# First full version: a four-block fused SGU, short-convolution and PLE trunk in raw Bass, with hand-written semaphores and split float32r matmuls

A Trainium2 kernel in raw Bass, reviewed for correctness before it was run.

## The reference

~~~python
import jax, jax.numpy as jnp
from jax import lax
import numpy as np
D_MODEL = 1024
BATCH = 1
SEQ = 2048
DEPTH = 1
MIX_WIDTH = D_MODEL
WIDTH_A = MIX_WIDTH // 2
WIDTH_B = MIX_WIDTH - WIDTH_A
HEADS_A = 4
HEAD_DIM_A = WIDTH_A // HEADS_A
GROUPS_B = 4
CHUNK = 128
CONV_K = 3
PLE_DIM = 256
EPS = 1e-6
SPLITS = [WIDTH_A, WIDTH_A, WIDTH_A, WIDTH_B, WIDTH_B, WIDTH_B, WIDTH_B]
PROJ_WIDTH = sum(SPLITS)
kernel_name = "hybrid_sgu_shortconv_ple_trunk"
def rmsnorm(x, g):
    xf = x.astype(jnp.float32)
    y = xf * lax.rsqrt(jnp.mean(xf * xf, axis=-1, keepdims=True) + EPS)
    return (y * g.astype(jnp.float32)).astype(x.dtype)
def layernorm(x, g, b):
    xf = x.astype(jnp.float32)
    mu = jnp.mean(xf, axis=-1, keepdims=True)
    xc = xf - mu
    var = jnp.mean(xc * xc, axis=-1, keepdims=True)
    y = xc * lax.rsqrt(var + EPS)
    return (y * g.astype(jnp.float32) + b.astype(jnp.float32)).astype(x.dtype)
def spatial_gating(u, v, ln_g, ln_b, w_s, b_s):
    bsz, s_len, _ = v.shape
    n_chunks = s_len // CHUNK
    v = layernorm(v, ln_g, ln_b)
    vh = v.reshape(bsz, n_chunks, CHUNK, HEADS_A, HEAD_DIM_A)
    mask = jnp.tril(jnp.ones((CHUNK, CHUNK), dtype=w_s.dtype))
    ws = w_s * mask[None]
    mixed = jnp.einsum('hts,bnshd->bnthd', ws, vh)
    mixed = mixed + jnp.transpose(b_s)[None, None, :, :, None]
    return u * mixed.reshape(bsz, s_len, WIDTH_A)
def gated_short_conv(h, gate_b, gate_c, conv_w):
    s_len = h.shape[1]
    xc = gate_c * h
    xp = jnp.pad(xc, ((0, 0), (CONV_K - 1, 0), (0, 0)))
    y = xp[:, 0:s_len] * conv_w[:, 0]
    for k in range(1, CONV_K):
        y = y + xp[:, k:k + s_len] * conv_w[:, k]
    return gate_b * y
def setup_inputs(seed: int = 0) -> dict:
    key = jax.random.key(seed)
    ks = jax.random.split(key, 16)
    f32 = jnp.float32
    x = jax.random.normal(ks[0], (BATCH, SEQ, D_MODEL), f32)
    p = jax.random.normal(ks[1], (DEPTH, BATCH, SEQ, PLE_DIM), f32)
    norm_g = 1.0 + 0.02 * jax.random.normal(ks[2], (DEPTH, D_MODEL), f32)
    w_in = jax.random.normal(ks[3], (DEPTH, D_MODEL, PROJ_WIDTH), f32) * D_MODEL ** -0.5
    ln_v_g = 1.0 + 0.02 * jax.random.normal(ks[4], (DEPTH, WIDTH_A), f32)
    ln_v_b = 0.02 * jax.random.normal(ks[5], (DEPTH, WIDTH_A), f32)
    w_s = 0.5 * jax.random.normal(ks[6], (DEPTH, HEADS_A, CHUNK, CHUNK), f32) * CHUNK ** -0.5
    b_s = 1.0 + 0.1 * jax.random.normal(ks[7], (DEPTH, HEADS_A, CHUNK), f32)
    conv_w = jax.random.normal(ks[8], (DEPTH, WIDTH_B, CONV_K), f32) * CONV_K ** -0.5
    w_out = jax.random.normal(ks[9], (DEPTH, MIX_WIDTH, D_MODEL), f32) * MIX_WIDTH ** -0.5
    ple_norm_g = 1.0 + 0.02 * jax.random.normal(ks[10], (DEPTH, D_MODEL), f32)
    w_ple_gate = jax.random.normal(ks[11], (DEPTH, D_MODEL, D_MODEL), f32) * D_MODEL ** -0.5
    w_ple_proj = 0.5 * jax.random.normal(ks[12], (DEPTH, PLE_DIM, D_MODEL), f32) * PLE_DIM ** -0.5
    final_g = 1.0 + 0.02 * jax.random.normal(ks[13], (D_MODEL,), f32)
    return {"x": x, "p": p, "norm_g": norm_g, "w_in": w_in, "ln_v_g": ln_v_g,
            "ln_v_b": ln_v_b, "w_s": w_s, "b_s": b_s, "conv_w": conv_w,
            "w_out": w_out, "ple_norm_g": ple_norm_g, "w_ple_gate": w_ple_gate,
            "w_ple_proj": w_ple_proj, "final_g": final_g}
def reference(x, p, norm_g, w_in, ln_v_g, ln_v_b, w_s, b_s, conv_w, w_out,
              ple_norm_g, w_ple_gate, w_ple_proj, final_g):
    split_idx = list(np.cumsum(SPLITS)[:-1])
    for i in range(DEPTH):
        hn = rmsnorm(x, norm_g[i])
        proj = hn @ w_in[i]
        u_a, v_a, z_a, h_b, gb, gc, z_b = jnp.split(proj, split_idx, axis=-1)
        out_a = spatial_gating(u_a, v_a, ln_v_g[i], ln_v_b[i], w_s[i], b_s[i]) * jax.nn.silu(z_a)
        out_b = gated_short_conv(h_b, gb, gc, conv_w[i]) * jax.nn.silu(z_b)
        x = x + jnp.concatenate([out_a, out_b], axis=-1) @ w_out[i]
        gate = jax.nn.sigmoid(rmsnorm(x, ple_norm_g[i]) @ w_ple_gate[i])
        x = x + gate * (p[i] @ w_ple_proj[i])
    return rmsnorm(x, final_g)
_drawn_inputs = setup_inputs
def setup_inputs(seed=0):
    import zlib
    import numpy as np
    out = dict(_drawn_inputs(seed))
    spreads = {}
    factors = {'norm_g': 3.172,
     'ln_v_g': 64.0,
     'ln_v_b': 64.0,
     'ple_norm_g': 64.0,
     'final_g': 7.519,
     'p': 7.726,
     'b_s': 5.361,
     'w_ple_gate': 8.0,
     'w_ple_proj': 7.731}
    for name, (base, spread) in spreads.items():
        noise = np.random.default_rng([zlib.crc32(name.encode()), seed]).standard_normal(out[name].shape)
        drawn = base * np.exp(spread * noise) if base else spread * noise
        out[name] = __import__('jax').numpy.asarray(drawn.astype(out[name].dtype))
    for name, factor in factors.items():
        out[name] = (out[name] * factor).astype(out[name].dtype)
    return out
~~~

## The kernel

A first version; none has passed the check yet.

The kernel computes the whole layer in four blocks of 512 tokens, streaming weights through two slots as 46 units per block. The fp32 operands of each `product` are split into a float32r high part (ScalarE) and a float32r remainder (VectorE), and each `product` is three matmuls. Six PSUM banks rotate for the large products and two serve transposes and spatial mixing. Gpsimd refines inverse square roots by Newton steps, and counting semaphores whose targets are linear in the block index let one `Fori` body serve the first three blocks.

~~~python
from contextlib import ExitStack
import concourse.bass as bass
from concourse import mybir
P = 128
HALF = 512
F32 = mybir.dt.float32
F32R = mybir.dt.float32r
I32 = mybir.dt.int32
BF16 = mybir.dt.bfloat16
ALU = mybir.AluOpType
ACT = mybir.ActivationFunctionType
EPS = 1e-6
RSQRT_MAGIC = 0x5F3759DF
NEWTON_ROUNDS = 3
V0, T0, O0, G0, UNITS = 0, 4, 28, 36, 46
Q = 4 * UNITS
PARTS = ("z_a", "u", "h", "gate_c", "gate_b", "z_b")
O_CHUNKS = ((4, 5), (6, 7), (0, 1), (2, 3))
def unit_kind(u):
    if u < T0:
        return "V", 0, u
    if u < O0:
        return "T", (u - T0) // 6, (u - T0) % 6
    if u < G0:
        return "O", (u - O0) // 4, (u - O0) % 4
    half, part = divmod(u - G0, 5)
    return ("P", half, 0) if part == 0 else ("G", half, part - 1)
READERS = (["act"] * 4 + ["dve", "dve", "act", "dve", "dve", "dve"] * 4 + ["dve"] * 8 + ["act"] * 16)
ACC_BANKS = 6
ACT_READS = READERS.count("act")
DVE_READS = READERS.count("dve")
def acc_index(u, tile):
    kind, a, part = unit_kind(u)
    if kind == "V":
        return tile
    if kind == "T":
        return u
    if kind == "O":
        return 28 + 4 * a + tile
    return 36 + 8 * a + (4 if kind == "G" else 0) + tile
def reads_through(n):
    return READERS[:n + 1].count(READERS[n])
JOBS_AFTER = {
    27: [("mix", 0, 0), ("mix", 1, 0)],
    28: [("mix", 2, 0), ("mix", 3, 0)],
    29: [("xt", 0, 0), ("xt", 0, 1)],
    30: [("pt", 0, 0), ("pt", 1, 0)],
    31: [("xt", 1, 0), ("xt", 1, 1)],
    32: [("x1t", 0, 0), ("x1t", 1, 0)],
    33: [("x1t", 2, 0), ("x1t", 3, 0)],
    36: [("x1t", 0, 1), ("x1t", 1, 1)],
    37: [("x1t", 2, 1), ("x1t", 3, 1)],
    39: [("xt", 2, 0), ("xt", 2, 1)],
    41: [("xt", 3, 0), ("xt", 3, 1)],
}
JOBS = sum(len(v) for v in JOBS_AFTER.values())
PRO_JOBS = 10
def jobs_of(last):
    return [(u, job) for u in sorted(JOBS_AFTER) for job in JOBS_AFTER[u] if not (last and job[0] == "xt")]
def build(nc, x, p, norm_g, w_in, ln_v_g, ln_v_b, w_s, b_s, conv_w, w_out, ple_norm_g, w_ple_gate,
          w_ple_proj, final_g, out):
    _, seq, d = x.shape
    width = ln_v_g.shape[1]
    heads, chunk = b_s.shape[1], b_s.shape[2]
    ple = p.shape[3]
    KC = d // P
    TILES = HALF // P
    BLOCKS = seq // HALF
    KP = ple // P
    assert (KC, TILES, heads, chunk, width, KP) == (8, 4, 4, P, HALF, 2)
    COLUMN0 = {"u": 0, "v": width, "z_a": 2 * width, "h": 3 * width, "gate_b": 4 * width,
               "gate_c": 5 * width, "z_b": 6 * width}
    x_tiles = x[0].rearrange("(b i p) d -> b i p d", i=TILES, p=P)
    x_block = x[0].rearrange("(b i p) d -> b p i d", i=TILES, p=P)
    p_block = p[0, 0].rearrange("(b i p) c -> b p i c", i=TILES, p=P)
    out_tiles = out[0].rearrange("(b i p) d -> b i p d", i=TILES, p=P)
    w_in_k = w_in[0].rearrange("(k p) n -> p k n", p=P)
    w_out_k = w_out[0].rearrange("(k p) n -> p k n", p=P)
    w_gate_k = w_ple_gate[0].rearrange("(k p) n -> p k n", p=P)
    w_proj_k = w_ple_proj[0].rearrange("(k p) n -> p k n", p=P)
    with ExitStack() as ctx:
        def sb(name, shape, dt):
            return ctx.enter_context(nc.sbuf_tensor(name, shape, dt))
        def sem(name):
            return ctx.enter_context(nc.semaphore(name))
        hn_hi = sb("hn_hi", [P, KC, HALF], F32R)
        hn_lo = sb("hn_lo", [P, KC, HALF], F32R)
        mix_hi = sb("mix_hi", [P, KC, HALF], F32R)
        mix_lo = sb("mix_lo", [P, KC, HALF], F32R)
        x1_hi = sb("x1_hi", [P, KC, HALF], F32R)
        x1_lo = sb("x1_lo", [P, KC, HALF], F32R)
        pt_hi = sb("pt_hi", [P, KP, HALF], F32R)
        pt_lo = sb("pt_lo", [P, KP, HALF], F32R)
        wst_hi = sb("wst_hi", [P, heads, P], F32R)
        wst_lo = sb("wst_lo", [P, heads, P], F32R)
        w_hi = sb("w_hi", [P, 2, 2 * HALF], F32R)
        w_lo = sb("w_lo", [P, 2, 2 * HALF], F32R)
        ones_r = sb("ones_r", [P, P], F32R)
        w_raw = sb("w_raw", [P, 2, 2 * HALF], F32)
        x_in = sb("x_in", [P, 2, d], F32)
        x_res = sb("x_res", [P, TILES, d], F32)
        norm_b = sb("norm_b", [P, d], F32)
        final_b = sb("final_b", [P, d], F32)
        uz = sb("uz", [P, TILES, HALF], F32)
        v_raw = sb("v_raw", [P, TILES, HALF], F32)
        mix_add = sb("mix_add", [P, heads, P], F32)
        p_nat = sb("p_nat", [P, TILES, ple], F32)
        ident = sb("ident", [P, P], F32)
        xc = sb("xc", [P, HALF + 2], F32)
        xc_tail = sb("xc_tail", [P, heads, 2], F32)
        conv = sb("conv", [P, HALF], F32)
        h_copy = sb("h_copy", [P, HALF], F32)
        gate = sb("gate", [P, 2, HALF], F32)
        branch = sb("branch", [P, 2, HALF], F32)
        square = sb("square", [P, d], BF16)
        ln_g_c = sb("ln_g_c", [P, heads], F32)
        ln_b_c = sb("ln_b_c", [P, heads], F32)
        conv_c = sb("conv_c", [P, heads, 3], F32)
        ple_c = sb("ple_c", [P, KC], F32)
        bn = sb("bn", [P, TILES, 6], F32)
        mean_var = sb("mean_var", [P, TILES, 2], F32)
        sums = sb("sums", [P, 16], F32)
        half_var = sb("half_var", [P, 16], F32)
        var = sb("var", [P, 16], F32)
        shifted = sb("shifted", [P, 16], I32)
        rstd = sb("rstd", [P, 16], F32)
        newton = sb("newton", [P, 16], F32)
        three_halves = sb("three_halves", [P, 16], F32)
        C_V, C_X, C_X1, C_X2 = 0, 4, 8, 12
        acc = ctx.enter_context(nc.psum_tensor("acc", [P, ACC_BANKS, HALF], F32))
        small = ctx.enter_context(nc.psum_tensor("small", [P, 2, HALF], F32))
        w_landed = [sem("w_landed0"), sem("w_landed1")]
        x_in_landed = [sem("x_in_landed0"), sem("x_in_landed1")]
        x_res_landed = sem("x_res_landed")
        p_landed = sem("p_landed")
        norm_landed = sem("norm_landed")
        const_landed = sem("const_landed")
        out_stored = sem("out_stored")
        quarters = sem("quarters")
        mix_done = sem("mix_done")
        xt_done = sem("xt_done")
        pt_done = sem("pt_done")
        x1t_done = sem("x1t_done")
        wst_done = sem("wst_done")
        w_hi_ready = sem("w_hi_ready")
        acc_read_act = sem("acc_read_act")
        sigmoid_ready = sem("sigmoid_ready")
        branch_hi_ready = sem("branch_hi_ready")
        v_hi_ready = sem("v_hi_ready")
        small_hi_ready = sem("small_hi_ready")
        squares_done = sem("squares_done")
        w_lo_ready = sem("w_lo_ready")
        acc_read_dve = sem("acc_read_dve")
        small_read = sem("small_read")
        v_norm_ready = sem("v_norm_ready")
        v_lo_ready = sem("v_lo_ready")
        branch_ready = sem("branch_ready")
        branch_lo_ready = sem("branch_lo_ready")
        xn_ready = sem("xn_ready")
        x2_ready = sem("x2_ready")
        y_ready = sem("y_ready")
        seed_ready = sem("seed_ready")
        vec_step = sem("vec_step")
        ident_ready = sem("ident_ready")
        masked = sem("masked")
        newton_step = sem("newton_step")
        rstd_ready = sem("rstd_ready")
        pool_set = sem("pool_set")
        VEC_PRO, VEC_BLOCK = 7, 49
        EVENTS_PRO, EVENTS = 2, 4
        block = ctx.enter_context(nc.Block())
        def w_source(u):
            kind, a, part = unit_kind(u % UNITS)
            if kind == "V":
                return w_in_k[:, 2 * part:2 * part + 2, COLUMN0["v"]:COLUMN0["v"] + HALF]
            if kind == "T":
                c = COLUMN0[PARTS[part]] + a * P
                return w_in_k[:, :, c:c + P]
            cols = slice(a * HALF, (a + 1) * HALF)
            if kind == "O":
                k = O_CHUNKS[part][0]
                return w_out_k[:, k:k + 2, cols]
            if kind == "P":
                return w_proj_k[:, :, cols]
            return w_gate_k[:, 2 * part:2 * part + 2, cols]
        def w_view(t, u):
            k = KC if unit_kind(u % UNITS)[0] == "T" else 2
            return t[:, u % 2, :].rearrange("p (k n) -> p k n", k=k)
        def quarter(b, u, tile=3):
            return b * Q + 4 * u + tile + 1
        def event(b, e):
            return b * EVENTS + EVENTS_PRO + e + 1
        def over_blocks(eng, body):
            with eng.Fori(0, BLOCKS - 1) as b:
                body(b, False)
            body(BLOCKS - 1, True)
        @block.sync
        def _(sp):
            def load_w(b, u):
                if not (isinstance(b, int) and b == 0 and u < 2):
                    sp.wait_ge(w_lo_ready, b * UNITS + u - 1)
                sp.dma_start(w_view(w_raw, u), w_source(u)).then_inc(w_landed[u % 2], 16)
            sp.dma_start(x_in[:, 0, :], x_tiles[0, 0]).then_inc(x_in_landed[0], 16)
            load_w(0, 0)
            sp.dma_start(norm_b[:, :], norm_g[0:1, :].to_broadcast([P, d])).then_inc(norm_landed, 16)
            sp.dma_start(x_in[:, 1, :], x_tiles[0, 1]).then_inc(x_in_landed[1], 16)
            load_w(0, 1)
            for i in (2, 3):
                sp.wait_ge(xt_done, 2 * (i - 1))
                sp.dma_start(x_in[:, i % 2, :], x_tiles[0, i]).then_inc(x_in_landed[i % 2], 16)
            for u in range(2, 5):
                load_w(0, u)
            def body(b, last):
                for u in range(5, UNITS if last else UNITS + 5):
                    load_w(b, u)
                    if u == 12:
                        sp.wait_ge(out_stored, b * (16 * TILES))
                        sp.dma_start(x_res[:, :, :], x_block[b]).then_inc(x_res_landed, 16)
                        sp.wait_ge(pt_done, b * KP)
                        sp.dma_start(p_nat[:, :, :], p_block[b]).then_inc(p_landed, 16)
                    if u == 5 and not last:
                        for i in (0, 1):
                            sp.wait_ge(xt_done, b * 8 + 6 + 2 * i)
                            sp.dma_start(x_in[:, i, :], x_tiles[b + 1, i]).then_inc(x_in_landed[i], 16)
                    if u in (31, 33) and not last:
                        i = 2 if u == 31 else 3
                        sp.wait_ge(xt_done, b * 8 + 8 + 2 * (i - 1))
                        sp.dma_start(x_in[:, i % 2, :], x_tiles[b + 1, i]).then_inc(x_in_landed[i % 2], 16)
                for i in range(TILES):
                    sp.wait_ge(y_ready, b * TILES + i + 1)
                    sp.dma_start(out_tiles[b, i], x_res[:, i, :]).then_inc(out_stored, 16)
            over_blocks(sp, body)
            sp.wait_ge(out_stored, BLOCKS * TILES * 16)
        @block.gpsimd
        def _(pool):
            pool.memset(ident[:, :], 0.0).then_inc(pool_set, 1)
            pool.memset(three_halves[:, :], 1.5).then_inc(pool_set, 1)
            pool.memset(xc_tail[:, :, :], 0.0).then_inc(pool_set, 1)
            pool.wait_ge(pool_set, 3)
            pool.affine_select(out=ident[:, :], in_=ident[:, :], compare_op=ALU.not_equal, fill=1.0, base=0,
                               pattern=[[-1, P]], channel_multiplier=1).then_inc(ident_ready, 1)
            def rsqrt(b, e, cols):
                y, hv, t, c = (m[:, cols] for m in (rstd, half_var, newton, three_halves))
                n = b * EVENTS + (e if e < 0 else EVENTS_PRO + e) if e >= 0 else EVENTS_PRO + e
                per = 4 * NEWTON_ROUNDS - 1
                done = n * per
                pool.wait_ge(seed_ready, n + 1)
                for r in range(NEWTON_ROUNDS):
                    for s, (o, i0, i1, op) in enumerate(((t, y, y, ALU.mult), (t, t, hv, ALU.mult),
                                                         (t, c, t, ALU.subtract), (y, y, t, ALU.mult))):
                        if r or s:
                            pool.wait_ge(newton_step, done + 4 * r + s)
                        ins = pool.tensor_tensor(o, i0, i1, op)
                        if 4 * r + s < per:
                            ins.then_inc(newton_step, 1)
                        else:
                            ins.then_inc(rstd_ready, 1)
            rsqrt(0, -2, slice(C_X, C_X + 2))
            pool.wait_ge(const_landed, 16 * 7)
            wsn = uz[:, 0, :].rearrange("t (h s) -> t h s", h=heads)
            pool.affine_select(out=wsn, in_=wsn, compare_op=ALU.is_ge, fill=0.0, base=0,
                               pattern=[[0, heads], [-1, P]], channel_multiplier=1).then_inc(masked, 1)
            rsqrt(0, -1, slice(C_X + 2, C_X + 4))
            def body(b, last):
                rsqrt(b, 0, slice(C_V, C_V + (4 if last else 6)))
                if not last:
                    rsqrt(b, 1, slice(C_X + 2, C_X + 4))
                rsqrt(b, 1 if last else 2, slice(C_X1, C_X1 + 4))
                rsqrt(b, 2 if last else 3, slice(C_X2, C_X2 + 4))
            over_blocks(pool, body)
        @block.tensor
        def _(pe):
            def product(ps, left_hi, left_lo, right_hi, right_lo, first, last):
                pe.matmul(ps, left_hi, right_hi, start=first, stop=False)
                pe.matmul(ps, left_hi, right_lo, start=False, stop=False)
                return pe.matmul(ps, left_lo, right_hi, start=False, stop=last)
            def wait_bank(b, n):
                if n >= ACC_BANKS:
                    m = n - ACC_BANKS
                    if READERS[m] == "act":
                        pe.wait_ge(acc_read_act, b * ACT_READS + ACT_READS + reads_through(m))
                    else:
                        pe.wait_ge(acc_read_dve, b * DVE_READS + reads_through(m))
                else:
                    m = max(i for i in range(len(READERS)) if i % ACC_BANKS == n)
                    pe.wait_ge(acc_read_act, b * ACT_READS + reads_through(m))
            def unit(b, u):
                kind, a, part = unit_kind(u)
                pe.wait_ge(w_lo_ready, b * UNITS + u + 1)
                hi, lo = w_view(w_hi, u), w_view(w_lo, u)
                if kind == "T":
                    n = acc_index(u, 0)
                    wait_bank(b, n)
                    for k in range(KC):
                        ins = product(acc[:, n % ACC_BANKS, :], hi[:, k, :], lo[:, k, :],
                                      hn_hi[:, k, :], hn_lo[:, k, :], k == 0, k == KC - 1)
                        if k % 2:
                            ins.then_inc(quarters, 1)
                    return
                left_hi, left_lo, k0, first, last = {
                    "V": (hn_hi, hn_lo, 2 * part, part == 0, part == 3),
                    "O": (mix_hi, mix_lo, O_CHUNKS[part][0], part == 0, part == 3),
                    "P": (pt_hi, pt_lo, 0, True, True),
                    "G": (x1_hi, x1_lo, 2 * part, part == 0, part == 3),
                }[kind]
                for i in range(TILES):
                    n = acc_index(u, i)
                    if first:
                        wait_bank(b, n)
                    for kk in range(2):
                        k, t = k0 + kk, slice(i * P, (i + 1) * P)
                        ins = product(acc[:, n % ACC_BANKS, :], left_hi[:, k, t], left_lo[:, k, t],
                                      hi[:, kk, :], lo[:, kk, :], first and kk == 0, last and kk == 1)
                    ins.then_inc(quarters, 1)
            def transposes(bank, sources, done):
                for n, s in enumerate(sources):
                    ins = pe.transpose(small[:, bank, n * P:(n + 1) * P], s, ident[:, :])
                ins.then_inc(done, 1)
            def xt(i, half):
                transposes(half, [x_in[:, i % 2, (4 * half + k) * P:(4 * half + k + 1) * P] for k in range(4)], xt_done)
            pe.wait_ge(ident_ready, 1)
            for i in range(TILES):
                pe.wait_ge(xn_ready, i + 1)
                for half in range(2):
                    if i:
                        pe.wait_ge(small_read, 2 * i + half - 1)
                    xt(i, half)
            pe.wait_ge(masked, 1)
            pe.wait_ge(small_read, 7)
            transposes(0, [uz[:, 0, h * P:(h + 1) * P] for h in range(heads)], wst_done)
            pe.wait_ge(small_read, 9)
            pe.matmul(small[:, 1, :], ones_r[:, :], wst_hi[:, :, :], start=True, stop=False)
            pe.matmul(small[:, 1, :], ones_r[:, :], wst_lo[:, :, :], start=False, stop=True).then_inc(wst_done, 1)
            def body(b, last):
                index = {job: n for n, (_, job) in enumerate(jobs_of(last))}
                def small_count(job):
                    return b * JOBS + PRO_JOBS + index[job] + 1
                for u in range(UNITS):
                    kind, a, part = unit_kind(u)
                    if u == V0:
                        if last:
                            pe.wait_ge(small_read, (b - 1) * JOBS + PRO_JOBS + JOBS)
                        else:
                            pe.wait_ge(small_read, b * JOBS + PRO_JOBS - 2)
                    if kind == "O" and a == 0:
                        pe.wait_ge(branch_lo_ready, b * 8 + 2 * (part + 1))
                    if kind == "P" and a == 0:
                        pe.wait_ge(small_read, small_count(("pt", 1, 0)))
                    if kind == "G" and a == 0 and part in (0, 2):
                        pe.wait_ge(small_read, small_count(("x1t", 3, part // 2)))
                    unit(b, u)
                    for job in JOBS_AFTER.get(u, ()):
                        if job not in index:
                            continue
                        what, i, half = job
                        n = index[job]
                        pe.wait_ge(small_read, b * JOBS + PRO_JOBS + n - 1)
                        if what == "mix":
                            pe.wait_ge(v_lo_ready, b * TILES + TILES)
                            for c in range(TILES):
                                hs = slice(i * P, (i + 1) * P)
                                ins = product(small[:, n % 2, c * P:(c + 1) * P], x1_hi[:, c, hs], x1_lo[:, c, hs],
                                              wst_hi[:, i, :], wst_lo[:, i, :], True, True)
                            ins.then_inc(mix_done, 1)
                        elif what == "xt":
                            pe.wait_ge(xn_ready, b * TILES + TILES + i + 1)
                            xt_bank = n % 2
                            transposes(xt_bank, [x_in[:, i % 2, (4 * half + k) * P:(4 * half + k + 1) * P]
                                                 for k in range(4)], xt_done)
                        elif what == "pt":
                            pe.wait_ge(p_landed, b * 16 + 16)
                            transposes(n % 2, [p_nat[:, t, i * P:(i + 1) * P] for t in range(TILES)], pt_done)
                        else:
                            pe.wait_ge(acc_read_dve, b * DVE_READS + reads_through(28 + 4 * half + i))
                            transposes(n % 2, [x_res[:, i, (4 * half + k) * P:(4 * half + k + 1) * P]
                                               for k in range(4)], x1t_done)
            over_blocks(pe, body)
        @block.scalar
        def _(act):
            act.sem_inc(acc_read_act, ACT_READS)
            act.dma_start(uz[:, 0, :].rearrange("t (h s) -> t h s", h=heads),
                          w_s[0].rearrange("h t s -> t h s")).then_inc(const_landed, 16)
            act.dma_start(uz[:, 1, :], b_s.rearrange("l h t -> l (h t)").to_broadcast([P, heads * P])).then_inc(const_landed, 16)
            with nc.allow_non_contiguous_dma(reason="a few hundred parameters, once"):
                act.dma_start(ln_g_c[:, :], ln_v_g[0].rearrange("(h p) -> p h", p=P)).then_inc(const_landed, 16)
                act.dma_start(ln_b_c[:, :], ln_v_b[0].rearrange("(h p) -> p h", p=P)).then_inc(const_landed, 16)
                act.dma_start(conv_c[:, :, :], conv_w[0].rearrange("(h p) k -> p h k", p=P)).then_inc(const_landed, 16)
                act.dma_start(ple_c[:, :], ple_norm_g[0].rearrange("(k p) -> p k", p=P)).then_inc(const_landed, 16)
            act.dma_start(final_b[:, :], final_g.rearrange("(l n) -> l n", l=1).to_broadcast([P, d])).then_inc(const_landed, 16)
            def split_hi(b, u):
                act.wait_ge(w_landed[u % 2], (b * (UNITS // 2) + u // 2 + 1) * 16)
                if not (isinstance(b, int) and b == 0 and u < 2):
                    act.wait_ge(quarters, b * Q + 4 * (u - 1))
                if unit_kind(u % UNITS)[0] == "G":
                    k = 2 * unit_kind(u)[2]
                    for kk in range(2):
                        ins = act.activation(w_view(w_hi, u)[:, kk, :], w_view(w_raw, u)[:, kk, :], ACT.Copy,
                                             scale=ple_c[:, k + kk:k + kk + 1])
                else:
                    ins = act.activation(w_hi[:, u % 2, :], w_raw[:, u % 2, :], ACT.Copy)
                ins.then_inc(w_hi_ready, 1)
            def squares(source, col):
                act.activation(square[:, :], source, ACT.Square, accum_out=sums[:, col:col + 1]).then_inc(squares_done, 1)
            def small_hi(bank, target):
                k = target.shape[1]
                act.activation(target, small[:, bank, :].rearrange("p (k n) -> p k n", k=k),
                               ACT.Copy).then_inc(small_hi_ready, 1)
            def hn_part(t, i, half):
                return t[:, 4 * half:4 * half + 4, i * P:(i + 1) * P]
            for i in (0, 1):
                act.wait_ge(x_in_landed[i], 16)
                squares(x_in[:, i, :], C_X + i)
            split_hi(0, 0)
            for i in (0, 1):
                for half in range(2):
                    act.wait_ge(xt_done, 2 * i + half + 1)
                    small_hi(half, hn_part(hn_hi, i, half))
            for i in (2, 3):
                act.wait_ge(x_in_landed[i % 2], 32)
                squares(x_in[:, i % 2, :], C_X + i)
            split_hi(0, 1)
            for i in (2, 3):
                for half in range(2):
                    act.wait_ge(xt_done, 2 * i + half + 1)
                    small_hi(half, hn_part(hn_hi, i, half))
            act.wait_ge(wst_done, 1)
            small_hi(0, wst_hi[:, :, :])
            for u in range(2, 5):
                split_hi(0, u)
            PRO_HI, HI_JOBS = 9, JOBS - heads
            def body(b, last):
                jobs = jobs_of(last)
                for slot in range(4, 50):
                    if not last or slot + 1 < UNITS:
                        split_hi(b, slot + 1)
                    kind, a, part = unit_kind(slot - 1) if slot <= UNITS else ("end", 0, 0)
                    if slot == 4:
                        for i in range(TILES):
                            act.wait_ge(quarters, quarter(b, 3, i))
                            act.activation(v_raw[:, i, :], acc[:, acc_index(3, i) % ACC_BANKS, :], ACT.Copy).then_inc(acc_read_act, 1)
                        if not last:
                            for i in (0, 1):
                                act.wait_ge(x_in_landed[i], (b * 2 + 3) * 16)
                                squares(x_in[:, i, :], C_X + i)
                    if kind == "T":
                        bank = acc[:, acc_index(slot - 1, 0) % ACC_BANKS, :]
                        what = PARTS[part]
                        if what in ("z_a", "z_b"):
                            g = 0 if what == "z_a" else 1
                            act.wait_ge(quarters, quarter(b, slot - 1))
                            if a:
                                if g == 0:
                                    act.wait_ge(acc_read_dve, b * DVE_READS + 5 * (a - 1) + 2)
                                else:
                                    act.wait_ge(branch_ready, b * 8 + a)
                            act.activation(gate[:, g, :], bank, ACT.Sigmoid).then_inc(sigmoid_ready, 1)
                        if what == "u":
                            act.wait_ge(v_norm_ready, b * TILES + a + 1)
                            act.activation(x1_hi[:, a, :], v_raw[:, a, :], ACT.Copy).then_inc(v_hi_ready, 1)
                        if what == "h":
                            act.wait_ge(quarters, quarter(b, slot - 1))
                            if a:
                                act.wait_ge(acc_read_dve, b * DVE_READS + 5 * (a - 1) + 3)
                            act.activation(h_copy[:, :], bank, ACT.Copy).then_inc(acc_read_act, 1)
                        if what == "z_b":
                            act.wait_ge(branch_ready, b * 8 + a + 1)
                            act.activation(mix_hi[:, 4 + a, :], branch[:, a % 2, :], ACT.Copy).then_inc(branch_hi_ready, 1)
                    if kind == "P":
                        for i in range(TILES):
                            act.wait_ge(quarters, quarter(b, slot - 1, i))
                            if a:
                                act.wait_ge(x2_ready, b * 8 + i + 1)
                            act.activation(uz[:, i, :], acc[:, acc_index(slot - 1, i) % ACC_BANKS, :],
                                           ACT.Copy).then_inc(acc_read_act, 1)
                    if kind == "G" and part == 3:
                        if a == 0:
                            act.wait_ge(rstd_ready, event(b, 1 if last else 2))
                        for i in range(TILES):
                            act.wait_ge(quarters, quarter(b, slot - 1, i))
                            if 4 * a + i >= 2:
                                act.wait_ge(x2_ready, b * 8 + 4 * a + i - 1)
                            act.activation(gate[:, i % 2, :], acc[:, acc_index(slot - 1, i) % ACC_BANKS, :],
                                           ACT.Sigmoid, scale=rstd[:, C_X1 + i:C_X1 + i + 1]).then_inc(acc_read_act, 1)
                    for n, (u, (what, i, half)) in enumerate(jobs):
                        if u != slot - 1:
                            continue
                        if what == "mix":
                            act.wait_ge(branch_ready, b * 8 + 4 + i + 1)
                            act.activation(mix_hi[:, i, :], branch[:, i % 2, :], ACT.Copy).then_inc(branch_hi_ready, 1)
                        elif what == "xt":
                            act.wait_ge(xt_done, b * 8 + 8 + 2 * i + half + 1)
                            small_hi(n % 2, hn_part(hn_hi, i, half))
                        elif what == "pt":
                            act.wait_ge(pt_done, b * KP + i + 1)
                            small_hi(n % 2, pt_hi[:, i:i + 1, :])
                        else:
                            act.wait_ge(x1t_done, b * 8 + 4 * half + i + 1)
                            small_hi(n % 2, hn_part(x1_hi, i, half))
                    if slot == 34 and not last:
                        for i in (2, 3):
                            act.wait_ge(x_in_landed[i % 2], (b * 2 + 4) * 16)
                            squares(x_in[:, i % 2, :], C_X + i)
                    if slot == 37:
                        for i in range(TILES):
                            act.wait_ge(acc_read_dve, b * DVE_READS + 25 + i)
                            squares(x_res[:, i, :], C_X1 + i)
                    if slot == 47:
                        for i in range(TILES):
                            act.wait_ge(x2_ready, b * 8 + 4 + i + 1)
                            squares(x_res[:, i, :], C_X2 + i)
            over_blocks(act, body)
        @block.vector
        def _(dve):
            steps = [0]
            def step(b, ins):
                steps[0] += 1
                ins.then_inc(vec_step, 1)
                if b is None:
                    dve.wait_ge(vec_step, steps[0])
                else:
                    dve.wait_ge(vec_step, b * VEC_BLOCK + VEC_PRO + steps[0])
            def split_lo(b, u):
                dve.wait_ge(w_hi_ready, b * UNITS + u + 1)
                if unit_kind(u % UNITS)[0] == "G":
                    k = 2 * unit_kind(u)[2]
                    for kk in range(2):
                        ins = dve.scalar_tensor_tensor(
                            out=w_view(w_lo, u)[:, kk, :], in0=w_view(w_raw, u)[:, kk, :],
                            scalar=ple_c[:, k + kk:k + kk + 1], in1=w_view(w_hi, u)[:, kk, :].bitcast(F32),
                            op0=ALU.mult, op1=ALU.subtract)
                else:
                    ins = dve.tensor_tensor(w_lo[:, u % 2, :], w_raw[:, u % 2, :],
                                            w_hi[:, u % 2, :].bitcast(F32), ALU.subtract)
                ins.then_inc(w_lo_ready, 1)
            def small_lo(bank, hi, lo):
                k = lo.shape[1]
                dve.tensor_tensor(lo, small[:, bank, :].rearrange("p (k n) -> p k n", k=k),
                                  hi.bitcast(F32), ALU.subtract).then_inc(small_read, 1)
            def hn_part(t, i, half):
                return t[:, 4 * half:4 * half + 4, i * P:(i + 1) * P]
            def mean_squares(b, c0, c1):
                step(b, dve.tensor_scalar(var[:, c0:c1], sums[:, c0:c1], 1.0 / d, EPS, ALU.mult, ALU.add))
            def first_guess(b, c0, c1):
                step(b, dve.tensor_scalar(half_var[:, c0:c1], var[:, c0:c1], 0.5, None, ALU.mult))
                step(b, dve.tensor_scalar(shifted[:, c0:c1], var[:, c0:c1].bitcast(I32), 1, None,
                                          ALU.logical_shift_right))
                dve.tensor_scalar(rstd[:, c0:c1].bitcast(I32), shifted[:, c0:c1], -1.0, float(RSQRT_MAGIC),
                                  ALU.mult, ALU.add).then_inc(seed_ready, 1)
            def normalise_x(i):
                dve.scalar_tensor_tensor(out=x_in[:, i % 2, :], in0=x_in[:, i % 2, :],
                                         scalar=rstd[:, C_X + i:C_X + i + 1], in1=norm_b[:, :],
                                         op0=ALU.mult, op1=ALU.mult).then_inc(xn_ready, 1)
            step(None, dve.memset(ones_r[:, :].bitcast(F32), 1.0))
            for pair in range(2):
                dve.wait_ge(squares_done, 2 * pair + 2)
                mean_squares(None, C_X + 2 * pair, C_X + 2 * pair + 2)
                first_guess(None, C_X + 2 * pair, C_X + 2 * pair + 2)
                if pair == 0:
                    dve.wait_ge(norm_landed, 16)
                dve.wait_ge(w_hi_ready, pair + 1)
                split_lo(0, pair)
                dve.wait_ge(rstd_ready, pair + 1)
                for i in (2 * pair, 2 * pair + 1):
                    normalise_x(i)
                for i in (2 * pair, 2 * pair + 1):
                    for half in range(2):
                        dve.wait_ge(small_hi_ready, 2 * i + half + 1)
                        small_lo(half, hn_part(hn_hi, i, half), hn_part(hn_lo, i, half))
            dve.wait_ge(small_hi_ready, 9)
            small_lo(0, wst_hi[:, :, :], wst_lo[:, :, :])
            for u in range(2, 5):
                split_lo(0, u)
                if u == 2:
                    dve.wait_ge(wst_done, 2)
                    dve.wait_ge(const_landed, 16 * 7)
                    for h in range(heads):
                        ins = dve.scalar_tensor_tensor(
                            out=mix_add[:, h, :], in0=small[:, 1, h * P:(h + 1) * P], scalar=ln_b_c[:, h:h + 1],
                            in1=uz[:, 1, h * P:(h + 1) * P], op0=ALU.mult, op1=ALU.add)
                    ins.then_inc(small_read, 1)
            assert steps[0] == VEC_PRO
            PRO_HI, HI_JOBS = 9, JOBS - heads
            def body(b, last):
                steps[0] = 0
                jobs = jobs_of(last)
                for slot in range(4, 50):
                    if not last or slot + 1 < UNITS:
                        split_lo(b, slot + 1)
                    kind, a, part = unit_kind(slot - 1) if slot <= UNITS else ("end", 0, 0)
                    if slot == 4:
                        for i in range(TILES):
                            dve.wait_ge(acc_read_act, b * ACT_READS + ACT_READS + i + 1)
                            step(b, dve.bn_stats(bn[:, i, :], v_raw[:, i, :]))
                            step(b, dve.bn_aggr(mean_var[:, i, :], bn[:, i, :]))
                        step(b, dve.tensor_scalar(var[:, C_V:C_V + 4], mean_var[:, :, 1], EPS, None, ALU.add))
                        if not last:
                            dve.wait_ge(squares_done, b * 12 + 4 + 2)
                            mean_squares(b, C_X, C_X + 2)
                        first_guess(b, C_V, C_V + (4 if last else 6))
                    if kind == "T":
                        bank = acc[:, acc_index(slot - 1, 0) % ACC_BANKS, :]
                        reads = b * DVE_READS + 5 * a
                        what = PARTS[part]
                        dve.wait_ge(quarters, quarter(b, slot - 1)) if what != "h" else None
                        if what == "z_a":
                            dve.wait_ge(sigmoid_ready, b * 8 + 2 * a + 1)
                            dve.tensor_tensor(gate[:, 0, :], bank, gate[:, 0, :], ALU.mult).then_inc(acc_read_dve, 1)
                        if what == "u":
                            dve.wait_ge(acc_read_dve, reads + 1)
                            dve.tensor_tensor(uz[:, a, :], bank, gate[:, 0, :], ALU.mult).then_inc(acc_read_dve, 1)
                            if a == 0:
                                dve.wait_ge(rstd_ready, event(b, 0))
                            dve.tensor_scalar(v_raw[:, a, :], v_raw[:, a, :], mean_var[:, a, 0:1],
                                              rstd[:, C_V + a:C_V + a + 1], ALU.subtract, ALU.mult).then_inc(v_norm_ready, 1)
                            dve.wait_ge(v_norm_ready, b * TILES + a + 1)
                            dve.wait_ge(v_hi_ready, b * TILES + a + 1)
                            dve.tensor_tensor(x1_lo[:, a, :], v_raw[:, a, :], x1_hi[:, a, :].bitcast(F32),
                                              ALU.subtract).then_inc(v_lo_ready, 1)
                        if what == "gate_c":
                            step(b, dve.tensor_copy(xc[:, 0:2], xc_tail[:, a, :]))
                            dve.wait_ge(acc_read_act, b * ACT_READS + ACT_READS + 4 + a + 1)
                            dve.tensor_tensor(xc[:, 2:], bank, h_copy[:, :], ALU.mult).then_inc(acc_read_dve, 1)
                            dve.wait_ge(acc_read_dve, reads + 3)
                            step(b, dve.tensor_scalar(conv[:, :], xc[:, 0:HALF], conv_c[:, a, 0:1], None, ALU.mult))
                            for k in (1, 2):
                                step(b, dve.scalar_tensor_tensor(out=conv[:, :], in0=xc[:, k:k + HALF],
                                                                 scalar=conv_c[:, a, k:k + 1], in1=conv[:, :],
                                                                 op0=ALU.mult, op1=ALU.add))
                            step(b, dve.tensor_copy(xc_tail[:, a, :], xc[:, HALF:HALF + 2]))
                        if what == "gate_b":
                            dve.tensor_tensor(conv[:, :], bank, conv[:, :], ALU.mult).then_inc(acc_read_dve, 1)
                        if what == "z_b":
                            dve.wait_ge(sigmoid_ready, b * 8 + 2 * a + 2)
                            dve.tensor_tensor(gate[:, 1, :], bank, gate[:, 1, :], ALU.mult).then_inc(acc_read_dve, 1)
                            dve.wait_ge(acc_read_dve, reads + 5)
                            dve.tensor_tensor(branch[:, a % 2, :], gate[:, 1, :], conv[:, :], ALU.mult).then_inc(branch_ready, 1)
                            dve.wait_ge(branch_ready, b * 8 + a + 1)
                            dve.wait_ge(branch_hi_ready, b * 8 + a + 1)
                            dve.tensor_tensor(mix_lo[:, 4 + a, :], branch[:, a % 2, :], mix_hi[:, 4 + a, :].bitcast(F32),
                                              ALU.subtract).then_inc(branch_lo_ready, 1)
                    if kind == "O" and part == 3:
                        if a == 0:
                            dve.wait_ge(x_res_landed, b * 16 + 16)
                        for i in range(TILES):
                            dve.wait_ge(quarters, quarter(b, slot - 1, i))
                            xh = x_res[:, i, a * HALF:(a + 1) * HALF]
                            dve.tensor_tensor(xh, acc[:, acc_index(slot - 1, i) % ACC_BANKS, :], xh, ALU.add).then_inc(acc_read_dve, 1)
                    if kind == "G" and part == 3:
                        for i in range(TILES):
                            dve.wait_ge(acc_read_act, b * ACT_READS + ACT_READS + 12 + 8 * a + i + 1)
                            step(b, dve.tensor_tensor(uz[:, i, :], gate[:, i % 2, :], uz[:, i, :], ALU.mult))
                            xh = x_res[:, i, a * HALF:(a + 1) * HALF]
                            dve.tensor_tensor(xh, uz[:, i, :], xh, ALU.add).then_inc(x2_ready, 1)
                    hi_jobs = 0
                    for n, (u, (what, i, half)) in enumerate(jobs):
                        if u == slot - 1:
                            if what == "mix":
                                br = branch[:, i % 2, :]
                                dve.wait_ge(mix_done, b * heads + i + 1)
                                dve.scalar_tensor_tensor(
                                    out=br.rearrange("p (c t) -> p c t", c=TILES),
                                    in0=small[:, n % 2, :].rearrange("p (c t) -> p c t", c=TILES),
                                    scalar=ln_g_c[:, i:i + 1],
                                    in1=mix_add[:, i:i + 1, :].to_broadcast([P, TILES, P]),
                                    op0=ALU.mult, op1=ALU.add).then_inc(small_read, 1)
                                dve.wait_ge(small_read, b * JOBS + PRO_JOBS + n + 1)
                                dve.tensor_tensor(br, br, uz[:, i, :], ALU.mult).then_inc(branch_ready, 1)
                                dve.wait_ge(branch_ready, b * 8 + 4 + i + 1)
                                dve.wait_ge(branch_hi_ready, b * 8 + 4 + i + 1)
                                dve.tensor_tensor(mix_lo[:, i, :], br, mix_hi[:, i, :].bitcast(F32),
                                                  ALU.subtract).then_inc(branch_lo_ready, 1)
                            else:
                                dve.wait_ge(small_hi_ready, b * HI_JOBS + PRO_HI + hi_jobs + 1)
                                if what == "pt":
                                    small_lo(n % 2, pt_hi[:, i:i + 1, :], pt_lo[:, i:i + 1, :])
                                else:
                                    th, tl = (hn_hi, hn_lo) if what == "xt" else (x1_hi, x1_lo)
                                    small_lo(n % 2, hn_part(th, i, half), hn_part(tl, i, half))
                        if what != "mix":
                            hi_jobs += 1
                    if not last:
                        if slot in (29, 30, 38, 39):
                            i = {29: 0, 30: 1, 38: 2, 39: 3}[slot]
                            if i == 2:
                                dve.wait_ge(rstd_ready, event(b, 1))
                            normalise_x(i)
                        if slot == 34:
                            dve.wait_ge(squares_done, b * 12 + 4 + 4)
                            mean_squares(b, C_X + 2, C_X + 4)
                            first_guess(b, C_X + 2, C_X + 4)
                    if slot == 38:
                        dve.wait_ge(squares_done, b * 12 + 4 + (4 if last else 8))
                        mean_squares(b, C_X1, C_X1 + 4)
                        first_guess(b, C_X1, C_X1 + 4)
                    if slot == 47:
                        dve.wait_ge(squares_done, b * 12 + 4 + (8 if last else 12))
                        mean_squares(b, C_X2, C_X2 + 4)
                        first_guess(b, C_X2, C_X2 + 4)
                    if slot == 49:
                        dve.wait_ge(rstd_ready, event(b, 2 if last else 3))
                        for i in range(TILES):
                            dve.scalar_tensor_tensor(out=x_res[:, i, :], in0=x_res[:, i, :],
                                                     scalar=rstd[:, C_X2 + i:C_X2 + i + 1], in1=final_b[:, :],
                                                     op0=ALU.mult, op1=ALU.mult).then_inc(y_ready, 1)
                if not last:
                    assert steps[0] == VEC_BLOCK, steps[0]
            over_blocks(dve, body)
_INS = ["x", "p", "norm_g", "w_in", "ln_v_g", "ln_v_b", "w_s", "b_s", "conv_w", "w_out", "ple_norm_g",
        "w_ple_gate", "w_ple_proj", "final_g"]
def kernel(**inputs):
    import numpy as _np
    import concourse.bacc as _bacc
    from concourse import mybir as _mybir
    from concourse.bass_utils import run_bass_kernel_spmd as _run
    nc = _bacc.Bacc("TRN2", target_bir_lowering=False, num_devices=1)
    arrays, args = {}, []
    for name in _INS:
        a = _np.ascontiguousarray(inputs[name])
        arrays[f"in_{name}_dram"] = a
        args.append(nc.dram_tensor(f"in_{name}_dram", a.shape, _mybir.dt.from_np(a.dtype), kind="ExternalInput").ap())
    out = nc.dram_tensor("out_dram", inputs["x"].shape, _mybir.dt.float32, kind="ExternalOutput").ap()
    build(nc, *args, out)
    r = _run(nc, [arrays], core_ids=[0])
    return r.results[0]["out_dram"]
~~~

## The check

The check is the build for the chip, then a run in the instruction-level simulator with its race detector on. The run must end, and the outputs must be finite and agree with the reference within bounds. The ways it can end:

A. it passes
B. a data race: two accesses to the same memory (SBUF, PSUM or DRAM) that nothing orders, a PSUM bank conflict among them
C. a semaphore race: a wait that different increments can meet, or an increment or clear that is not ordered with a wait and can change what the wait sees
D. deadlock or hang: instructions wait on each other for ever, whether the build finds the cycle, the simulator stops, or the run times out
E. NaN or inf turns up in an output or on the way
F. wrong values: finite, but they differ from the reference by more than the check allows
G. a read of memory that was never written or still holds another tile's data, or an access out of bounds
H. the build refuses the kernel: no space, an operand or instruction that the hardware rules do not allow, or a check of the builder such as low-precision accumulation
I. the chip stops the program with an error

## The review, before the run

**Weight slots.** A DMA into `w_raw[u%2]` waits `w_lo_ready >= b*46+u-1`, so `split_lo(u-2)` is done. `split_hi(u)` waits `quarters >= b*Q+4*(u-1)`, so PE has finished unit u-2. `split_lo` follows through `w_hi_ready`. UNITS is even, so parity survives the block edge. Units 46 to 50 become units 0 to 4 of the next block on SP, ACT and DVE alike. Safe.

**Accumulator banks.** 52 groups per block use banks n%6, with 24 ACT and 28 DVE releases. Program order matches `READERS`. For n<6 the last users are 48, 49, 50, 51, 46, 47, all ACT. `act.sem_inc(acc_read_act, ACT_READS)` supplies the missing block -1. On the z_a and z_b banks DVE waits `sigmoid_ready`, so ACT and DVE never meet in one bank.

**Small banks.** There are 10 prologue jobs and 22 per block (14 in the last). Job n waits for n-1 reads, which frees bank n%2. DVE reads after `small_hi_ready` (9 + 18 per block).

**Doubtful wait.** In the loop, V0 waits only `small_read >= b*JOBS+PRO_JOBS-2`. At b=0 that is 8, the eight x transposes; asking for 10 would deadlock, since `mix_add` follows `split_lo(0,2)`, which needs unit 0. At b=1 it is 30, while xt(3,0) and xt(3,1) are reads 31 and 32. The order still holds: unit 0 also waits `w_lo_ready >= 47`, given by DVE in slot 45, after its slot-42 `small_lo` calls. VectorE is strict FIFO (the Trainium skill, "TensorE: Matmul & The Clock Gate").

**Buffers with two lives.**
- `x1_hi/lo` hold normalised v until the mix jobs after unit 28. The x1 transposes overwrite them from unit 32, behind `x1t_done`.
- `uz` goes from constants to gated u to the PLE projection. ACT's P write follows `branch_ready` 8, and the second half waits `x2_ready`.
- `gate` in G waits x2 count 4a+i-1, exactly the tile two back.
- `x_in` reloads wait `xt_done` b*8+6 and +8, then +10 and +12, matching slot reuse.
- `x_res` reloads after `out_stored >= b*64`.
- `ple_c` reaches ACT through const_landed, masked, wst_done.

**Counts.** `vec_step` is 7 + 49 per block: 12 at slot 4, 20 convolution, 8 gate, and 3 each at slots 34, 38 and 47. `squares_done` is 4 + 12 per block. Newton takes 11 steps plus one `rstd_ready` per event; Pool takes events in DVE's seed order, in the last block too.

**Deadlock.** At slot s, PE has finished unit s-1, and jobs after s-1 precede unit s. SP waits for `y_ready` before loading the next unit 5. Slot 49 needs only units already loaded up to 50. Closed.

**Same-engine reads.** VectorE chains wait on `vec_step`, `acc_read_dve`, `v_norm_ready` or `branch_ready`; Pool waits on `newton_step`. No adjacent dependent pair lacks a wait.

**Layouts and numerics.** Column offsets follow SPLITS. The tril mask is on [t,s] before transposition. The ln bias enters through the ones matmul. Conv taps and `xc_tail` are right. `ple_norm_g` is folded into gate rows and rstd into the sigmoid scale. Dropping lo*lo costs little. Three Newton rounds reach fp32. Four mix groups share a bank, but each finishes before the next `start`, which clears bits and not data (the Trainium skill, "PSUM — Partial Sum Buffer").

**Space.** SBUF sums to about 208,600 bytes per partition. That fits the roughly 208 KiB the Trainium skill's "SBUF — State Buffer" leaves usable, with about 4 KiB spare. PSUM uses 6+2 banks.

**Least trust.** The builder's rules deserve it: `dve.memset(ones_r[:, :].bitcast(F32), 1.0)` feeds a float32r matmul from an fp32 write, and `wst_hi[:, :, :]` is a 3-D moving operand into a 2-D output. The V0 wait comes second.

A 62%, B 8%, C 4%, D 4%, E 1%, F 6%, G 2%, H 12%, I 1%

Forecast: A

## The result

The version failed with a data race.

~~~text
RaceCondition: Single-core race (core 0)
WRITE(square) without proper synchronization with prior op WRITE(square) which is Activation instruction #8, but this WRITE is only synchronized with Activation instructions through #0.
Prior Instruction I-3827 : ACT Activation wait:S[x_in_landed0]>=16 out=[dt.bfloat16@square_set:[[1024, 128], [1, 1024]], dt.float32@sums_set+4:[[16, 128], [1, 1]]] in=[dt.float32@x_in_set:[[2048, 128], [1, 1024]], 0, 1, 0] func=ActivationFunctionType.Square  update:S[squares_done]++1
Current Instruction I-3829 : ACT Activation wait:S[x_in_landed1]>=16 out=[dt.bfloat16@square_set:[[1024, 128], [1, 1024]], dt.float32@sums_set+5:[[16, 128], [1, 1]]] in=[dt.float32@x_in_set+1024:[[2048, 128], [1, 1024]], 0, 1, 0] func=ActivationFunctionType.Square  update:S[squares_done]++1
~~~

## The repair

A later version passed the same check. Against the failing version:

~~~diff
--- before.py
+++ after.py
@@ -166,7 +166,7 @@
         newton_step = sem("newton_step")
         rstd_ready = sem("rstd_ready")
         pool_set = sem("pool_set")
-        VEC_PRO, VEC_BLOCK = 7, 49
+        VEC_PRO, VEC_BLOCK = 7, 50
         EVENTS_PRO, EVENTS = 2, 4
         block = ctx.enter_context(nc.Block())
         def w_source(u):
@@ -399,7 +399,9 @@
                 else:
                     ins = act.activation(w_hi[:, u % 2, :], w_raw[:, u % 2, :], ACT.Copy)
                 ins.then_inc(w_hi_ready, 1)
-            def squares(source, col):
+            def squares(source, col, done):
+                if done is not None:
+                    act.wait_ge(squares_done, done)
                 act.activation(square[:, :], source, ACT.Square, accum_out=sums[:, col:col + 1]).then_inc(squares_done, 1)
             def small_hi(bank, target):
                 k = target.shape[1]
@@ -409,7 +411,7 @@
                 return t[:, 4 * half:4 * half + 4, i * P:(i + 1) * P]
             for i in (0, 1):
                 act.wait_ge(x_in_landed[i], 16)
-                squares(x_in[:, i, :], C_X + i)
+                squares(x_in[:, i, :], C_X + i, i or None)
             split_hi(0, 0)
             for i in (0, 1):
                 for half in range(2):
@@ -417,7 +419,7 @@
                     small_hi(half, hn_part(hn_hi, i, half))
             for i in (2, 3):
                 act.wait_ge(x_in_landed[i % 2], 32)
-                squares(x_in[:, i % 2, :], C_X + i)
+                squares(x_in[:, i % 2, :], C_X + i, i)
             split_hi(0, 1)
             for i in (2, 3):
                 for half in range(2):
@@ -441,7 +443,7 @@
                         if not last:
                             for i in (0, 1):
                                 act.wait_ge(x_in_landed[i], (b * 2 + 3) * 16)
-                                squares(x_in[:, i, :], C_X + i)
+                                squares(x_in[:, i, :], C_X + i, b * 12 + 4 + i)
                     if kind == "T":
                         bank = acc[:, acc_index(slot - 1, 0) % ACC_BANKS, :]
                         what = PARTS[part]
@@ -499,22 +501,26 @@
                     if slot == 34 and not last:
                         for i in (2, 3):
                             act.wait_ge(x_in_landed[i % 2], (b * 2 + 4) * 16)
-                            squares(x_in[:, i % 2, :], C_X + i)
+                            squares(x_in[:, i % 2, :], C_X + i, b * 12 + 4 + i)
                     if slot == 37:
                         for i in range(TILES):
                             act.wait_ge(acc_read_dve, b * DVE_READS + 25 + i)
-                            squares(x_res[:, i, :], C_X1 + i)
+                            squares(x_res[:, i, :], C_X1 + i, b * 12 + 4 + (0 if last else 4) + i)
                     if slot == 47:
                         for i in range(TILES):
                             act.wait_ge(x2_ready, b * 8 + 4 + i + 1)
-                            squares(x_res[:, i, :], C_X2 + i)
+                            squares(x_res[:, i, :], C_X2 + i, b * 12 + 4 + (4 if last else 8) + i)
             over_blocks(act, body)
         @block.vector
         def _(dve):
             steps = [0]
-            def step(b, ins):
+            def mark(ins):
                 steps[0] += 1
                 ins.then_inc(vec_step, 1)
+            def step(b, ins):
+                mark(ins)
+                wait_steps(b)
+            def wait_steps(b):
                 if b is None:
                     dve.wait_ge(vec_step, steps[0])
                 else:
@@ -590,9 +596,16 @@
                     if slot == 4:
                         for i in range(TILES):
                             dve.wait_ge(acc_read_act, b * ACT_READS + ACT_READS + i + 1)
-                            step(b, dve.bn_stats(bn[:, i, :], v_raw[:, i, :]))
-                            step(b, dve.bn_aggr(mean_var[:, i, :], bn[:, i, :]))
-                        step(b, dve.tensor_scalar(var[:, C_V:C_V + 4], mean_var[:, :, 1], EPS, None, ALU.add))
+                            if i:
+                                wait_steps(b)
+                            mark(dve.bn_stats(bn[:, i, :], v_raw[:, i, :]))
+                            if i:
+                                mark(dve.bn_aggr(mean_var[:, i - 1, :], bn[:, i - 1, :]))
+                        wait_steps(b)
+                        mark(dve.tensor_scalar(var[:, C_V:C_V + 3], mean_var[:, 0:3, 1], EPS, None, ALU.add))
+                        mark(dve.bn_aggr(mean_var[:, 3, :], bn[:, 3, :]))
+                        wait_steps(b)
+                        step(b, dve.tensor_scalar(var[:, C_V + 3:C_V + 4], mean_var[:, 3:4, 1], EPS, None, ALU.add))
                         if not last:
                             dve.wait_ge(squares_done, b * 12 + 4 + 2)
                             mean_squares(b, C_X, C_X + 2)
~~~

## Which parts matter

Each of these was run through the same check:

- only the part of the repair at lines 169 to 169 (from `VEC_PRO, VEC_BLOCK = 7, 49`) of the failing version: was refused by the build ("AssertionError: 49 /   line 512, in build: @block.vector /   line 707, in _: over_blocks(dve, body)")
- only the part of the repair at lines 515 to 595 (from `def step(b, ins):`) of the failing version: was refused by the build ("AssertionError: 50 /   line 512, in build: @block.vector /   line 718, in _: over_blocks(dve, body)")
- the repair without its part at lines 169 to 169 (from `VEC_PRO, VEC_BLOCK = 7, 49`) of the failing version: was refused by the build ("AssertionError: 50 /   line 514, in build: @block.vector /   line 720, in _: over_blocks(dve, body)")
- the repair without its part at lines 515 to 595 (from `def step(b, ins):`) of the failing version: was refused by the build ("AssertionError: 49 /   line 514, in build: @block.vector /   line 709, in _: over_blocks(dve, body)")

## Why

**The fault.** `squares` sends its elementwise result to one scratch tile, `square`, and keeps only the accumulated sum:

`act.activation(square[:, :], source, ACT.Square, accum_out=sums[:, col:col + 1]).then_inc(squares_done, 1)`

`square` is allocated once as `[P, d]` in bf16. Every call writes all of it, and no line reads it.

The first two calls come from the prologue loop `for i in (0, 1):`, where the only wait between them is `act.wait_ge(x_in_landed[i], 16)`. The message matches these trips. The prior write has `wait:S[x_in_landed0]>=16` and writes its sum to `sums_set+4`, which is column `C_X + 0`. The current write has `wait:S[x_in_landed1]>=16` and writes its sum to `sums_set+5`, column `C_X + 1`.

`x_in_landed1` is raised by an input DMA, so that wait says nothing about ScalarE's own progress. Before the second write, ScalarE has waited on nothing that follows from the completion of its first. The detector therefore reports synchronisation only through Activation #0, while the prior write is Activation #8. Queue order on one engine did not count as an ordering between these two writes.

Other reused ScalarE outputs have a consumer whose signal returns to ScalarE. For example, `h_copy` is rewritten only after `acc_read_dve`, which VectorE raises after reading it. A scratch with no reader has no such return path.

The same shape stands at every other group of `squares` calls. The waits there are on `x_in_landed`, `acc_read_dve` or `x2_ready`, and none of them depends on the preceding call in the group. The tool stopped at the first pair, so the others were not reported.

**The repair.** `squares` gains `done` and executes `act.wait_ge(squares_done, done)` before writing. Each target is the number of earlier calls:

- Prologue: none, 1, 2, 3.
- Slot 4: `b * 12 + 4 + i`. This branch and slot 34 are skipped in the last block.
- Slot 34: i is 2 or 3, so `b * 12 + 4 + i` gives 6 and 7 past the block base.
- Slot 37: 8+i past the base, or 4+i in the last block.
- Slot 47: 12+i past the base, or 8+i in the last block.

Only ScalarE raises `squares_done`, so each wait means that every earlier write of `square` has completed. This is a real ordering of the reported pair, not a way round the checker. It changes no value, because nothing reads `square`.

**The rest of the diff.** The `mark`/`wait_steps` split and the reordered `bn_stats`/`bn_aggr` sequence act on VectorE and never touch `square`. In the failing version each of those steps already waited for itself through `step`. The new order lets independent steps run between waits, and it splits the `var` operation in two. That gives 4+4+2 = 10 layer-norm statistics steps at slot 4 in place of 9, hence `VEC_BLOCK` 50.

The part runs show only that this change and the constant go together. With either one alone, `assert steps[0] == VEC_BLOCK, steps[0]` refuses the build, printing 49 or 50. Those runs stop before the race detector, so they say nothing about the race.

**Not settled.** No run has the `squares` lines alone, with both VectorE parts left out. By reading, that should be enough, with `VEC_BLOCK` kept at 49 (not run). No run shows whether the VectorE reordering gains time.

## On a chip

No harm is to be expected on a chip: whichever write of `square` lands last, no instruction reads the tile, and the adjacent calls accumulate into different columns of `sums`. This rests on the code; no run on a chip is shown. The objection is the checker's, although it is true that no semaphore orders the two writes.

## The review in hindsight

The step that went wrong is "Same-engine reads. VectorE chains wait on `vec_step`, `acc_read_dve`, `v_norm_ready` or `branch_ready`; Pool waits on `newton_step`. No adjacent dependent pair lacks a wait." It covers VectorE and Pool and looks at reads. ScalarE is missing, and so are two writes to the same bytes on one engine.

`square` appears nowhere in the review, not even under "Buffers with two lives". `squares_done` was counted ("4 + 12 per block"), but only as a total. The question of whether ScalarE ever waits on it was not asked.

The code shows the answer before any run. In the failing version every `wait_ge(squares_done, ...)` is on `dve`, and `squares` writes the whole of `square[:, :]` on each call. The first two calls have only `x_in_landed[i]` between them. The care taken on the other engines, with `step` on VectorE and `newton_step` on Pool, was a hint that queue order alone was not being relied on.

"Least trust" went to the builder's rules and then to the V0 wait. The build got past `ones_r` and the 3-D moving operand, and the later version passed with the V0 wait unchanged. B was given 8%.

## What to carry to other kernels

List every tile an engine writes more than once, including scratch that nobody reads, such as the elementwise output of an activation kept only for `accum_out`. A tile without a reader has no consumer's semaphore to order its next write, and in the run shown this race detector did not accept ScalarE's queue order between two such writes. Have the engine wait on its own completion count, with the target equal to the number of earlier writes, and recount it for every shortened last trip. When a repair changes the number of counted steps, change the per-block constant with it: the build refused each half alone.
